# A change to a kernel

A Trainium2 kernel in raw Bass. Each change is traced through the code before it is run; then its result is given, and at the end why.

## The inputs

From the reference program:

~~~python
D_MODEL = 1024
BATCH = 1
SEQ = 512
DEPTH = 1
RWKV_HEADS = 8
RWKV_HEAD_DIM = 64
RWKV_WIDTH = RWKV_HEADS * RWKV_HEAD_DIM
DECAY_LORA = 32
ICLR_LORA = 32
VRES_LORA = 32
GATE_LORA = 96
SGU_GROUPS = 4
SGU_WIDTH = 256
SGU_CHUNK = 128
CONV_WIDTH = 256
CONV_KERNEL = 31
N_BRANCHES = 3
OFF_R = 0
OFF_K = OFF_R + RWKV_WIDTH
OFF_V = OFF_K + RWKV_WIDTH
OFF_WL = OFF_V + RWKV_WIDTH
OFF_AL = OFF_WL + DECAY_LORA
OFF_GL = OFF_AL + ICLR_LORA
RWKV_COLS = OFF_GL + GATE_LORA
OFF_SGU = RWKV_COLS
OFF_CONV = OFF_SGU + 2 * SGU_WIDTH
OFF_GATE = OFF_CONV + 2 * CONV_WIDTH
IN_COLS = OFF_GATE + N_BRANCHES * D_MODEL
OFF_VRES = IN_COLS
N_EXPERTS = 32
N_GROUPS = 4
EXPERTS_PER_GROUP = N_EXPERTS // N_GROUPS
TOP_K = 2
D_EXPERT = 512
EXPERT_BLOCK = 256
ALPHA = (2 * DEPTH) ** 0.25
BETA = (8 * DEPTH) ** -0.25
LN_EPS = 1e-5
GN_EPS = 64e-5
kernel_name = 'hybrid_rwkv7_sgu_conformer_grouped_moe'
~~~

The reference program's inputs, by name, type and shape:

~~~text
x: float32 [1, 512, 1024]
w_in_first: float32 [1024, 5792]
w_in_rest: float32 [0, 1024, 5824]
rwkv_mu: float32 [1, 1696]
rwkv_mu_vres: float32 [0, 32]
rwkv_w0: float32 [1, 512]
rwkv_w_up: float32 [1, 32, 512]
rwkv_a0: float32 [1, 512]
rwkv_a_up: float32 [1, 32, 512]
rwkv_g_up: float32 [1, 96, 512]
rwkv_v0: float32 [0, 512]
rwkv_v_up: float32 [0, 32, 512]
rwkv_k_k: float32 [1, 512]
rwkv_k_a: float32 [1, 512]
rwkv_r_k: float32 [1, 8, 64]
rwkv_gn_g: float32 [1, 512]
rwkv_gn_b: float32 [1, 512]
rwkv_w_o: float32 [1, 512, 1024]
sgu_ln_g: float32 [1, 256]
sgu_ln_b: float32 [1, 256]
sgu_w: float32 [1, 4, 128, 128]
sgu_b: float32 [1, 4, 128]
sgu_w_o: float32 [1, 256, 1024]
conv_dw: float32 [1, 31, 256]
conv_db: float32 [1, 256]
conv_ln_g: float32 [1, 256]
conv_ln_b: float32 [1, 256]
conv_w_o: float32 [1, 256, 1024]
w_out: float32 [1, 1024, 1024]
ln1_g: float32 [1, 1024]
ln1_b: float32 [1, 1024]
router_w: float32 [1024, 32]
router_b: float32 [32]
moe_w_gate: float32 [1, 32, 1024, 512]
moe_w_up: float32 [1, 32, 1024, 512]
moe_w_down: float32 [1, 32, 512, 1024]
ln2_g: float32 [1, 1024]
ln2_b: float32 [1, 1024]
~~~

## The kernel

This version passes the check below. Parts that the changes do not touch are left out, as marked.

~~~python
from contextlib import ExitStack
import numpy as np
import concourse.bass as bass
from concourse import mybir
F32 = mybir.dt.float32
I32 = mybir.dt.int32
U32 = mybir.dt.uint32
ALU = mybir.AluOpType
ACT = mybir.ActivationFunctionType
AX_X = mybir.AxisListType.X
ADD, SUB, MUL, MAX = ALU.add, ALU.subtract, ALU.mult, ALU.max
P = 128
T, D = 512, 1024
KT = D // P
TT = T // P
HD = 64
RW = 512
HP = RW // P
LORA_W, LORA_A, LORA_G = 32, 32, 96
SGU = 256
CONV, TAPS = 256, 31
OFF_WL = 3 * RW
OFF_GL = OFF_WL + LORA_W + LORA_A
OFF_SGU = OFF_GL + LORA_G
OFF_CONV = OFF_SGU + 2 * SGU
OFF_GATE = OFF_CONV + 2 * CONV
ALPHA = 2 ** 0.25
LN_EPS, GN_EPS = 1e-5, 64e-5
DECAY_SCALE = float(np.exp(-0.5))
N_EXP, GROUPS, TOPK, FE = 32, 4, 2, 512
PER_GROUP = N_EXP // GROUPS
SLOTS = 64
MORE = T * TOPK // SLOTS - 1
PASSES = N_EXP + MORE + 1
GU = KT * 2 * FE
WD = FE // P * D
CHUNK = 2 * 2 * FE
NCH = (GU + WD) // CHUNK
BIG = 1e30
MU, W0, A0, KK_, KA_, RK_, GNG, GNB, CDB, CLG, CLB, CDW = 0, 14, 18, 22, 26, 30, 34, 38, 42, 44, 46, 48
N_PAR = CDW + 2 * TAPS
CONSTS = {}
def constant_table():
    i, j = np.arange(P)[:, None], np.arange(P)[None, :]
    same64, same16 = i // 64 == j // 64, i // 16 == j // 16
    ic, jc = i % HD, np.arange(HD)[None, :]
    blocks = {
        "ident": i == j,
        "within16": same16 & (j < i),
        "within16T": same16 & (i < j),
        "across16": same64 & ~same16 & (j < i),
        "beforeT": ic < jc,
        "uptoT": ic <= jc,
        "head_ones": same64,
        "ident_twice": (i % 64) == np.arange(64)[None, :],
        "ones": np.ones((P, P), bool),
        "earlier": i < j,
        "slot_iota": j % SLOTS + 0 * i,
        "iota": np.arange(64)[None, :] + np.zeros((P, 1)),
        "expert_left": N_EXP - np.arange(N_EXP)[None, :] + np.zeros((P, 1)),
        "group_left": GROUPS - np.arange(GROUPS)[None, :] + np.zeros((P, 1)),
        "token": np.arange(P)[:, None] + P * np.arange(TT)[None, :],
        "half": np.arange(P)[:, None] // SLOTS,
    }
    at, parts = 0, []
    for name, b in blocks.items():
        CONSTS[name] = (at, b.shape[1])
        at += b.shape[1]
        parts.append(b.astype(np.float32))
    return np.ascontiguousarray(np.concatenate(parts, 1))
TABLE = constant_table()
FILL = {"prep": 14, "turned": 2, "scores": 4, "solve": 1, "chain": 1, "y": 3, "mean": 3, "var": 0}
CHUNKS = T // HD
PER_PAIR = (3 * D // P // HP) * KT
FILL["var"] = PER_PAIR - sum(v * {"chain": CHUNKS - 1, "solve": 6}.get(k, 1) for k, v in FILL.items())
GATE_TILES = 3 * D // P
assert FILL["var"] >= 0
def column_tiles():
    tiles = [(OFF_CONV + P * i, P) for i in range(4)]
    tiles += [(OFF_SGU + SGU + P * i, P) for i in range(2)]
    tiles += [(OFF_SGU + P * i, P) for i in range(2)]
    tiles += [(OFF_WL, LORA_W + LORA_A), (OFF_GL, LORA_G)]
    g = 0
    for hp in range(HP):
        tiles += [(RW * n + P * hp, P) for n in range(3)]
        tiles += [(OFF_GATE + P * (g + i), P) for i in range(GATE_TILES // HP)]
        g += GATE_TILES // HP
    return tiles
TILES = column_tiles()
RING = 4
V_TILES = (4, 5)
def phase_after(tile):
    if tile < 4:
        return tile + 1
    if tile < 6:
        return 8
    return tile + 3
class Gates:
    def __init__(self):
        self.done = 0
    def step(self, n):
        first = self.done
        self.done += n
        return range(first, self.done)
def phase_of_gate(g):
    per = GATE_TILES // HP
    return 12 + (3 + per) * (g // per) + 3 + g % per
def tile_of_phase(ph):
    return ph if ph < 4 else (4 if ph < 8 else ph - 2)
def program(nc, x_tok, xT, w_in, par, table, lora, rows, sgu_b, sgu_wT, w_o, w_out, router_w, zeros, w_gu, w_down, out):
    with ExitStack() as ctx:
        def sb(name, shape, dt=F32):
            return ctx.enter_context(nc.sbuf_tensor(name, shape, dt))
        def sem(name):
            return ctx.enter_context(nc.semaphore(name))
        const = sb("const", [P, TABLE.shape[1]])
        par_sb = sb("par_sb", [P, N_PAR + 8])
        lora_sb = sb("lora_sb", [P, 2, RW])
        xT_sb = sb("xT_sb", [P, KT, T])
        ring = sb("ring", [P, RING, KT, P])
        gates = sb("gates", [P, GATE_TILES, T])
# ... lines 122 to 127 left out
        ARENA = 23700
        arena = sb("arena", [P, ARENA])
        proj = ctx.enter_context(nc.psum_tensor("proj", [P, 2, T], F32))
        bank = ctx.enter_context(nc.psum_tensor("bank", [P, 6, T], F32))
        def C(name):
            at, n = CONSTS[name]
            return const[:, at:at + n]
        def par_col(c):
            return par_sb[:, c:c + 1]
        CLG_S, GNG_S, EPS_CONV, EPS_GN = N_PAR, N_PAR + 2, N_PAR + 6, N_PAR + 7
        class Cut:
            def __init__(self, base):
                self.at = base
            def __call__(self, n, **split):
                v = arena[:, self.at:self.at + n]
                self.at += n
                assert self.at <= ARENA, self.at
                return v.rearrange(split["r"], **split["k"]) if split else v
# ... lines 146 to 148 left out
        PADDED = T + TAPS - 1
        conv_in = cut(2 * PADDED, r="p (i t) -> p i t", k=dict(i=2))
        conv_acc = cut(2 * T, r="p (i t) -> p i t", k=dict(i=2))
        conv_sq = cut(2 * T, r="p (i t) -> p i t", k=dict(i=2))
        conv_rs = cut(T)
        sgu_u = cut(2 * T, r="p (i t) -> p i t", k=dict(i=2))
        sgu_v = cut(TT * SGU, r="p (c d) -> p c d", k=dict(c=TT))
        sgu_w = cut(4 * P, r="p (g q) -> p g q", k=dict(g=4))
# ... lines 157 to 164 left out
        iclr, decay = cut(T), cut(T)
        kk, sq = cut(T), cut(T)
        v_, cum, kh, inv, norm, kkn = (cut(T) for _ in range(6))
# ... lines 168 to 170 left out
        carry = cut(T)
        KS, VS = (slice(0, HD), slice(HD, P)), (slice(HD, P), slice(0, HD))
        def per_chunk(n):
            return cut(8 * n, r="p (h j n) -> p h j n", k=dict(h=2, j=TT))
        X0, Y0, Y1, Y2 = (per_chunk(P) for _ in range(4))
        V, AK = (per_chunk(HD) for _ in range(2))
        BR, KR = (per_chunk(P) for _ in range(2))
        L16, L16T, LX, ZT = (per_chunk(P) for _ in range(4))
        E, ET = (arena[:, at:at + 2 * T].rearrange("p (h j n) -> p h j n", h=2, j=TT) for at in (8 * T, 10 * T))
# ... lines 180 to 186 left out
        wo_sb = cut(8 * D, r="p (k n) -> p k n", k=dict(k=8))
# ... lines 188 to 191 left out
        x1 = ring[:, :, :, :].rearrange("p s k c -> p s (k c)")
        ln_rows = xT_sb[:, :, :].rearrange("p k t -> p (k t)").rearrange("p (i d) -> p i d", i=4)
# ... lines 194 to 212 left out
        def late(where, flat, n):
            at = place[where]
            place[where] += n
            return flat[:, at:at + n]
        rw_sb = late("lora", lora_flat, KT * N_EXP).rearrange("p (k e) -> p k e", k=KT)
        rb_sb = late("lora", lora_flat, N_EXP)
        scores = late("lora", lora_flat, TT * N_EXP).rearrange("p (c e) -> p c e", c=TT)
# ... lines 220 to 229 left out
        assert place["raw"] <= 2 * (T + 1)
        x1_dram = nc.dram_tensor("x1_rows", (T * 2, D // 2), F32).ap()
        y_dram = nc.dram_tensor("y_rows", (PASSES * SLOTS, D), F32).ap()
        s_const, s_par, s_x, s_small, s_lnrows, s_sgub = map(sem, ["const_in", "par_in", "xT_in", "sgu_par_in", "ln_rows_in", "sgu_bias_in"])
        s_win = [sem(f"ring_in{i}") for i in range(RING)]
        s_proj = sem("proj_done")
        s_projfree = sem("proj_read")
# ... lines 237 to 239 left out
        s_masked = sem("sgu_w_masked")
        s_convin, s_pads = sem("conv_in_ready"), sem("pads_zeroed")
        s_scaled = sem("gains_scaled")
        s_convacc, s_convsum, s_convsq, s_convvar, s_convn = map(sem, ["conv_acc", "conv_sum", "conv_sq", "conv_var", "conv_norm"])
        s_convout = sem("conv_out_ready")
        s_vln, s_mix, s_sguout = map(sem, ["v_normed", "mixed_in_psum", "sgu_out_ready"])
        s_early = sem("early_done")
# ... lines 247 to 249 left out
        s_z, s_iclr, s_decay = map(sem, ["z_in_psum", "iclr_ready", "decay_ready"])
        s_sq, s_ss, s_pr, s_bs, s_ch = map(sem, ["kk_squared", "kk_norm_psum", "rk_product", "bonus_psum", "channels_ready"])
        s_v = sem("v_ready")
        s_tr, s_tma, s_tmd = map(sem, ["turned", "turned_out_act", "turned_out_dve"])
# ... lines 254 to 256 left out
        s_zero, s_cumlog, s_cum = sem("zeros_set"), sem("decay_logs_summed"), sem("decay_products_ready")
        s_cm, s_ce = sem("chain_psum"), sem("chain_out")
        s_ymm, s_y, s_mu, s_yc, s_var, s_out = map(sem, ["y_psum", "y_out", "y_mean", "y_centred", "y_var", "pair_done"])
        s_wo, s_wout, s_xtok = map(sem, ["w_o_in", "w_out_in", "x_tok_in"])
        s_mm3, s_mread, s_m3, s_merged = map(sem, ["branches_psum", "branches_read", "products_ready", "merged_ready"])
        s_mx, s_pre = sem("mixed_psum"), sem("residual_added")
        s_x1, s_st = sem("x1_ready"), sem("stored")
# ... lines 264 to 275 left out
        block = ctx.enter_context(nc.Block())
        @block.sync
        def _(sp):
            sp.dma_start(const[:, :], table).then_inc(s_const, 16)
            wv = w_in.rearrange("(k p) c -> p k c", p=P)
            for n, (c0, w) in enumerate(TILES):
                if n >= RING:
                    sp.wait_ge(s_proj, phase_after(n - RING))
                sp.dma_start(ring[:, n % RING, :, 0:w], wv[:, :, c0:c0 + w]).then_inc(s_win[n % RING], 16)
                if n == 0:
                    for k in range(0, KT, 4):
                        sp.dma_start(xT_sb[:, k:k + 4, :], xT[:, k:k + 4, :]).then_inc(s_x, 16)
            for q in range(N_EXP, PASSES):
                sp.dma_start(y_dram[q * SLOTS:(q + 1) * SLOTS, :], zeros).then_inc(s_ypad, 16)
            sp.wait_ge(s_proj, phase_after(len(TILES) - 1))
            sp.dma_start(x1, x_tok.rearrange("(c p) d -> p c d", p=P)).then_inc(s_xtok, 16)
            sp.dma_start(ln_rows, rows[:, 2 * SGU:2 * SGU + 4 * D].partition_broadcast(P).rearrange("p a (i d) -> p (a i) d", i=4)).then_inc(s_lnrows, 16)
            sp.wait_ge(s_dm, 18 * HP)
            sp.dma_start(wo_sb, w_o.rearrange("(k p) n -> p k n", p=P)).then_inc(s_wo, 16)
            sp.wait_ge(s_out, HP)
            sp.dma_start(rw_sb[:, :, :], router_w.rearrange("(k p) e -> p k e", p=P)).then_inc(s_rw, 16)
            sp.dma_start(rb_sb[:, :], rows[:, 2 * SGU + 4 * D:].partition_broadcast(P).rearrange("p a e -> p (a e)")).then_inc(s_rw, 16)
            sp.dma_start(wout_sb, w_out.rearrange("(k p) n -> p k n", p=P)).then_inc(s_wout, 16)
            def chunk_src(e, c):
                n = c * CHUNK
                return w_gu[e, :, n:n + CHUNK] if n < GU else w_down[e, :, n - GU:n - GU + CHUNK]
            def load(b, c, e):
                sp.dma_start(w_set[b][:, c * CHUNK:(c + 1) * CHUNK], chunk_src(e, c)).then_inc(s_w[b][c], 16)
            sp.wait_ge(s_m3, KT)
            for c in range(NCH):
                load(0, c, 0)
            for c in range(TT):
                sp.wait_ge(s_x1, c + 1)
                sp.dma_start(x1_dram.rearrange("(t h) d -> t (h d)", h=2)[c * P:(c + 1) * P, :], x1[:, c, :]).then_inc(s_x1st, 16)
            sp.wait_ge(s_mx, 2 * TT)
            for c in range(NCH):
                load(1, c, 1)
            with sp.Fori(1, N_EXP // 2) as i:
                for b in range(2):
                    for c in range(NCH):
                        sp.wait_ge(s_used, i * (2 * NCH) + (b - 2) * NCH + c + 1)
                        e = sp.snap(i * 2 + b, min_val=0, max_val=N_EXP - 1)
                        n = c * CHUNK
                        src = w_gu[bass.ds(e, 1), :, n:n + CHUNK] if n < GU else w_down[bass.ds(e, 1), :, n - GU:n - GU + CHUNK]
                        sp.dma_start(w_set[b][:, n:n + CHUNK], src.rearrange("a p n -> (a p) n")).then_inc(s_w[b][c], 16)
            sp.wait_ge(s_tab, 3)
            more = sp.value_load(more_i[0:1, 0:1], min_val=0, max_val=MORE)
            with sp.If(more > 0):
                with sp.Fori(0, more) as i:
                    e = sp.value_load(more_exp[0:1, bass.ds(i, 1)], min_val=0, max_val=N_EXP - 1)
                    for c in range(NCH):
                        sp.wait_ge(s_used, i * NCH + (N_EXP - 1) * NCH + c + 1)
                        n = c * CHUNK
                        src = w_gu[bass.ds(e, 1), :, n:n + CHUNK] if n < GU else w_down[bass.ds(e, 1), :, n - GU:n - GU + CHUNK]
                        sp.dma_start(w_set[0][:, n:n + CHUNK], src.rearrange("a p n -> (a p) n")).then_inc(s_w[0][c], 16)
            for c in range(TT):
                sp.wait_ge(s_x2, c + 1)
                sp.dma_start(out[c * P:(c + 1) * P, :], x1[:, c, :]).then_inc(s_st, 16)
            sp.wait_ge(s_st, 16 * TT)
        @block.gpsimd
        def _(pool):
            pool.dma_start(sgu_w, sgu_wT).then_inc(s_small, 16)
            pool.dma_start(sgu_ln, rows[:, 0:2 * SGU].partition_broadcast(P).rearrange("p a (i d) -> p (a i) d", i=2)).then_inc(s_small, 16)
            for g in range(4):
                pool.dma_start(sgu_bias[HD * (g % 2):HD * (g % 2) + HD, g // 2, :],
# ... lines 341 to 382 left out
            def gather(p):
                pool.tensor_copy(idx_now[:, 0:1], idx_tab[:, bass.ds(p, 1)]).then_inc(s_idx, 1)
                pool.wait_ge(s_idx, p + 1)
                pool.sem_inc(s_begun, 1)
                pool.indirect_dma_start(xe, None, x1_dram, bass.IndirectOffsetOnAxis(ap=idx_now[:, 0:1], axis=0),
                                        bounds_check=last_half_row, oob_is_err=False).then_inc(s_xe, 16)
# ... lines 389 to 409 left out
        def _(act):
            act.dma_start(par_sb[:, 0:N_PAR], par).then_inc(s_par, 16)
            act.dma_start(lora_sb[:, :, :], lora).then_inc(s_par, 16)
            state_ = {"phase": 0, "raw": 0, "seq": 0}
            def take(out, func, rows_=P, **kw):
                ph = state_["phase"]
                act.wait_ge(s_proj, ph + 1)
                n = SGU if 4 <= ph < 8 else T
                act.activation(out, proj[0:rows_, ph % 2, 0:n], func, **kw).then_inc(s_projfree, 1)
                state_["phase"] += 1
            def take_raw(rows_=P):
                n = state_["raw"]
                if n == 0:
                    act.wait_ge(s_pads, 2)
                if n >= 2:
                    act.wait_ge(s_rawfree, n - 1)
                ph = state_["phase"]
                act.wait_ge(s_proj, ph + 1)
                act.activation(raw[0:rows_, n % 2, 1:T + 1], proj[0:rows_, ph % 2, :], ACT.Copy).then_inc(s_projfree, 1)
                state_["phase"] += 1
                state_["raw"] += 1
# ... lines 431 to 437 left out
                take(sgu_u[:, i, :], ACT.Gelu)
            take_raw(LORA_W + LORA_A)
            take_raw(LORA_G)
            act.wait_ge(s_vstat, 1)
            act.activation(sgu_rs, sgu_rs, ACT.Sqrt).then_inc(s_vroot, 1)
            act.wait_ge(s_lora, 2)
            act.activation(wl_al[0:LORA_W, :], wl_al[0:LORA_W, :], ACT.Tanh).then_inc(s_th, 1)
            act.activation(gl[0:LORA_G, :], gl[0:LORA_G, :], ACT.Sigmoid).then_inc(s_th, 1)
            act.wait_ge(s_scaled, 1)
            act.wait_ge(s_convvar, 1)
            act.activation(conv_rs, bank[:, 1, :], ACT.Sqrt, bias=par_col(EPS_CONV)).then_inc(s_convroot, 1)
            for i in range(2):
                act.wait_ge(s_convn, i + 1)
                act.wait_ge(s_scaled, 1)
                act.activation(conv_out[:, i, :], conv_sq[:, i, :], ACT.Silu, bias=par_col(CLB + i),
                               scale=par_col(CLG_S + i)).then_inc(s_convout, 1)
            act.wait_ge(s_early, 1)
            gate = Gates()
            def evac_gates(n):
                for mm in gate.step(n):
                    if mm % KT == KT - 1:
                        g = mm // KT
                        assert state_["phase"] == phase_of_gate(g)
                        take(gates[:, g, :], ACT.Sigmoid)
            for hp in range(HP):
                act.wait_ge(s_z, hp + 1)
                act.activation(decay, bank[:, 0, :], ACT.Sigmoid, bias=par_col(W0 + hp)).then_inc(s_decay, 1)
                act.activation(iclr, bank[:, 1, :], ACT.Sigmoid, bias=par_col(A0 + hp)).then_inc(s_iclr, 1)
                take_raw()
                act.wait_ge(s_cumlog, hp + 1)
                act.activation(cum, inv, ACT.Exp, scale=-DECAY_SCALE)
                act.activation(inv, inv, ACT.Exp, scale=DECAY_SCALE).then_inc(s_cum, 1)
                take_raw()
                take_raw()
                act.wait_ge(s_ss, hp + 1)
                act.activation(norm, bank[:, 2, :], ACT.Sqrt).then_inc(s_norm, 1)
# ... lines 474 to 483 left out
                def out(stage, *copies):
                    for g in range(2):
                        act.wait_ge(s_dm, 18 * hp + 2 * (stage - 1) + g + 1)
                        for dst, b in copies:
                            d = dst(g)
                            n = d.shape[-1]
                            ins = act.activation(d, bank[:, 3 * g + b, 0:TT * n].rearrange("p (j n) -> p j n", j=TT), ACT.Copy)
                        ins.then_inc(s_da, 1)
# ... lines 492 to 517 left out
            def one_pass(p):
                act.wait_ge(s_hp, p + 1)
                act.activation(h_silu, bank[:, 0, 0:FE // 2], ACT.Silu).then_inc(s_silu, 1)
                act.wait_ge(s_yp, p + 1)
                act.activation(y_e, bank[:, 1, :], ACT.Copy, scale=gate_tab[:, bass.ds(p, 1)]).then_inc(s_ye, 1)
                act.wait_ge(s_ye, p + 1)
                act.sem_inc(s_yfree, 1)
                dst = y_dram.rearrange("(q s) (h d) -> q h s d", s=SLOTS, h=2)
                for h in range(2):
                    act.dma_start(dst[bass.ds(p, 1), h, :, :].rearrange("q s d -> (q s) d"), y_e[SLOTS * h:SLOTS * h + SLOTS, :]).then_inc(s_yst, 16)
                act.wait_ge(s_yst, p * 32 + 32)
# ... lines 529 to 538 left out
        def _(dve):
            seq = {"n": 0, "raw": 0}
            def then(ins):
                seq["n"] += 1
                ins.then_inc(s_dve, 1)
                dve.wait_ge(s_dve, seq["n"])
            dve.wait_ge(s_par, 32)
            dve.tensor_scalar(par_sb[:, CLG_S:CLG_S + 2], par_sb[:, CLG:CLG + 2], CONV ** 0.5, None, MUL)
            dve.memset(par_sb[:, EPS_CONV:EPS_CONV + 1], CONV * LN_EPS)
# ... lines 548 to 552 left out
            for i in range(2):
                dve.tensor_tensor(conv_in[:, i, TAPS - 1:PADDED], conv_val[:, i, :], conv_gate[:, i, :], MUL).then_inc(s_convin, 1)
            dve.wait_ge(s_convin, 2)
            for tap in range(TAPS):
                for i in range(2):
                    src, w = conv_in[:, i, tap:tap + T], par_col(CDW + TAPS * i + tap)
                    if tap >= 1:
                        dve.wait_ge(s_convacc, 2 * tap + i - 1)
                    if tap == 0:
                        ins = dve.tensor_scalar(conv_acc[:, i, :], src, w, par_col(CDB + i), MUL, ADD)
                    else:
                        ins = dve.scalar_tensor_tensor(conv_acc[:, i, :], src, w, conv_acc[:, i, :], MUL, ADD)
                    ins.then_inc(s_convacc, 1)
            def shift(dst, mu, rows_=P, done=None):
                n = seq["raw"]
                seq["raw"] += 1
                ph = 10 + n if n < 2 else 12 + (3 + GATE_TILES // HP) * ((n - 2) // 3) + (n - 2) % 3
                dve.wait_ge(s_projfree, ph + 1)
                now, before = raw[0:rows_, n % 2, 1:T + 1], raw[0:rows_, n % 2, 0:T]
                then(dve.tensor_tensor(dst, before, now, SUB))
                dve.scalar_tensor_tensor(dst, dst, par_sb[0:rows_, MU + mu:MU + mu + 1], now, MUL, ADD).then_inc(s_rawfree, 1)
# ... lines 574 to 585 left out
            then(ins)
            dve.wait_ge(s_small, 32)
            then(dve.tensor_tensor(sgu_v, sgu_v, sgu_ln[:, 0:1, :].broadcast_to([P, TT, SGU]), MUL))
            dve.tensor_tensor(sgu_v, sgu_v, sgu_ln[:, 1:2, :].broadcast_to([P, TT, SGU]), ADD).then_inc(s_vln, 1)
            shift(wl_al[0:LORA_W + LORA_A, :], 12, LORA_W + LORA_A)
            shift(gl[0:LORA_G, :], 13, LORA_G)
            dve.wait_ge(s_rawfree, 2)
            dve.sem_inc(s_lora, 2)
            dve.wait_ge(s_convsum, 1)
            for i in range(2):
                ins = dve.scalar_tensor_tensor(conv_acc[:, i, :], bank[:, 0, :], -1.0 / CONV, conv_acc[:, i, :], MUL, ADD)
            then(ins)
            for i in range(2):
                dve.tensor_tensor(conv_sq[:, i, :], conv_acc[:, i, :], conv_acc[:, i, :], MUL).then_inc(s_convsq, 1)
            dve.wait_ge(s_convroot, 1)
            then(dve.reciprocal(conv_rs, conv_rs))
            for i in range(2):
                dve.tensor_tensor(conv_sq[:, i, :], conv_acc[:, i, :], conv_rs, MUL).then_inc(s_convn, 1)
            dve.wait_ge(s_mix, 1)
            dve.wait_ge(s_sgub, 64)
            dve.wait_ge(s_projfree, 10)
            for i in range(2):
# ... lines 608 to 610 left out
            then(ins)
            dve.tensor_tensor(sgu_out[:, :, :], sgu_mix, sgu_u, MUL).then_inc(s_early, 1)
            dve.wait_ge(s_early, 1)
            dve.wait_ge(s_convout, 2)
            dve.wait_ge(s_const, 16)
            chunked = "p (c n) -> p c n"
            then(dve.memset(carry, 1.0))
            then(dve.memset(carry[:, ::HD], 0.0))
            for hp in range(HP):
                dve.wait_ge(s_decay, hp + 1)
                dve.tensor_tensor_scan(inv, carry, decay, 0.0, MUL, ADD).then_inc(s_cumlog, 1)
                shift(r_, 0 + hp)
                shift(k_, 4 + hp)
                dve.wait_ge(s_rawfree, 2 + 3 * hp + 2)
                then(dve.tensor_scalar(kk, k_, par_col(KK_ + hp), None, MUL))
                dve.tensor_tensor(sq, kk, kk, MUL).then_inc(s_sq, 1)
                dve.wait_ge(s_iclr, hp + 1)
                then(dve.tensor_scalar(kh, iclr, 1.0, par_col(KA_ + hp), SUB, MUL))
                then(dve.scalar_tensor_tensor(kh, kh, 1.0, k_, ADD, MUL))
                dve.scalar_tensor_tensor(kkn, r_, par_col(RK_ + hp), kh, MUL, MUL).then_inc(s_pr, 1)
# ... lines 631 to 654 left out
                def mask(name, n=P):
                    at = CONSTS[name][0]
                    return const[:, at:at + n].unsqueeze(1).broadcast_to([P, 2 * TT, n])
                def both(t):
                    return t.rearrange("p h j n -> p (h j) n")
                def spread(src, name, dst):
                    return dve.tensor_tensor(both(dst).rearrange("p u (c n) -> p u c n", c=2), src.unsqueeze(2).broadcast_to([P, 2 * TT, 2, HD]),
                                             mask(name).rearrange("p u (c n) -> p u c n", c=2), MUL)
# ... lines 663 to 675 left out
                def stage(n, f):
                    for g in range(2):
                        dve.wait_ge(s_dm, 18 * hp + 2 * (n - 1) + g + 1)
                        f(g, lambda b, n=P: bank[:, 3 * g + b, 0:TT * n].rearrange("p (j n) -> p j n", j=TT)).then_inc(s_dd, 1)
                def grow(g, b):
                    return dve.tensor_tensor(ZT[:, g], ZT[:, g], b(2), ADD)
                def grow_and_keep(g, b):
                    grow(g, b)
                    return dve.tensor_copy(L16T[:, g], b(1))
# ... lines 685 to 695 left out
                def maps(n, g, dst, own):
                    src = bank[:, 3 * g + 1:3 * g + 3, :].rearrange("p c (j w n) -> p w j c n", j=TT, w=2)[:, n]
                    return dve.tensor_tensor(dst[:, g].rearrange("p j (c n) -> p j c n", c=2), src, own.rearrange("p (j c n) -> p j c n", j=TT, c=2), ADD)
# ... lines 699 to 747 left out
            def bc(name, shape, n=None):
                v = C(name) if n is None else C(name)[:, 0:n]
                return v.unsqueeze(1).broadcast_to([P, shape, n or CONSTS[name][1]])
            NG = TT * GROUPS
# ... lines 752 to 779 left out
            KC = TOPK * TT
            hot_f = hot[:, :, :, :].rearrange("p k c e -> p (k c) e")
            work = rt[0].rearrange("p (n e) -> p n e", n=KC)
            GATE_, RANK, QUOT, EXP_, BASE, PASS_, POS, TMP, FLAG = range(2, 11)
            def picked(dst, row):
                then(dve.tensor_tensor(work, hot_f, row, MUL))
                then(dve.tensor_reduce(small[:, dst, :], work, AX_X, ADD))
# ... lines 787 to 802 left out
            EXTRA, INCL, FIRST, ZERO = range(4)
# ... lines 804 to 843 left out
            def one_pass(p, tokens_only=False):
                dve.wait_ge(s_hp, p + 1)
                dve.wait_ge(s_silu, p + 1)
                dve.tensor_tensor(h_e, h_silu, bank[:, 0, FE // 2:FE], MUL).then_inc(s_h, 1)
                turned(p + 1)
                dve.wait_ge(s_hTp, p + 1)
                dve.tensor_copy(hT, bank[:, 3, 0:FE // 2].rearrange("p (c s) -> p c s", c=2)).then_inc(s_hT, 1)
            def turned(p):
                dve.wait_ge(s_xeTp, p + 1)
                dve.tensor_copy(xeT, bank[:, 2, :].rearrange("p (c s) -> p c s", c=4)).then_inc(s_xeT, 1)
# ... lines 854 to 860 left out
            for c in range(TT):
# ... lines 862 to 874 left out
                then(dve.tensor_tensor(x1[:, c, :], x1[:, c, :], ln_rows[:, 2, :], MUL))
                dve.tensor_tensor(x1[:, c, :], x1[:, c, :], ln_rows[:, 3, :], ADD).then_inc(s_x2, 1)
        @block.tensor
        def _(pe):
            st = {"phase": 0, "tile": 0}
            def open_phase():
                ph = st["phase"]
                st["phase"] += 1
                if ph >= 2:
                    pe.wait_ge(s_projfree, ph - 1)
                return ph % 2
            def tile_in():
                n = st["tile"]
                st["tile"] += 1
                pe.wait_ge(s_win[n % RING], 16 * (n // RING + 1))
                return n % RING
            def channels(w=P):
                slot, b = tile_in(), open_phase()
                for k in range(KT):
                    ins = pe.matmul(proj[0:w, b, :], ring[:, slot, k, 0:w], xT_sb[:, k, :], start=(k == 0), stop=(k == KT - 1))
                ins.then_inc(s_proj, 1)
            pe.wait_ge(s_x, 32)
            for _ in range(4):
                channels()
            slot = tile_in()
            tile_in()
            for c in range(TT):
                b = open_phase()
                for k in range(KT):
                    ins = pe.matmul(proj[:, b, 0:SGU], xT_sb[:, k, c * P:(c + 1) * P],
                                    ring[:, slot:slot + 2, k, :], start=(k == 0), stop=(k == KT - 1))
                ins.then_inc(s_proj, 1)
            for _ in range(2):
                channels()
            channels(LORA_W + LORA_A)
            channels(LORA_G)
            pe.wait_ge(s_vln, 1)
            pe.wait_ge(s_masked, 1)
            for g in range(4):
                for c in range(TT):
                    at = HD * (g % 2)
                    ins = pe.matmul(bank[at:at + HD, 2 + g // 2, c * P:(c + 1) * P], sgu_v[:, c, g * HD:(g + 1) * HD],
                                    sgu_w[:, g, :], start=True, stop=True)
            ins.then_inc(s_mix, 1)
            pe.wait_ge(s_const, 16)
            pe.wait_ge(s_convacc, 2 * TAPS)
            for i in range(2):
                ins = pe.matmul(bank[:, 0, :], C("ones"), conv_acc[:, i, :], start=(i == 0), stop=(i == 1))
            ins.then_inc(s_convsum, 1)
            pe.wait_ge(s_convsq, 2)
            for i in range(2):
                ins = pe.matmul(bank[:, 1, :], C("ones"), conv_sq[:, i, :], start=(i == 0), stop=(i == 1))
            ins.then_inc(s_convvar, 1)
            pe.wait_ge(s_early, 1)
            pe.wait_ge(s_convn, 2)
            gate = Gates()
            gate_at = {}
            def fill(n):
                for mm in gate.step(n):
                    k = mm % KT
                    if k == 0:
                        gate_at["slot"], gate_at["bank"] = tile_in(), open_phase()
                    ins = pe.matmul(proj[:, gate_at["bank"], :], ring[:, gate_at["slot"], k, :], xT_sb[:, k, :],
                                    start=(k == 0), stop=(k == KT - 1))
                    if k == KT - 1:
                        ins.then_inc(s_proj, 1)
            for hp in range(HP):
                ch = slice(P * hp, P * hp + P)
                if hp == 0:
                    pe.wait_ge(s_th, 2)
                    pe.wait_ge(s_par, 32)
                else:
                    pe.wait_ge(s_out, hp)
                pe.matmul(bank[:, 0, :], lora_sb[0:LORA_W, 0, ch], wl_al[0:LORA_W, :], start=True, stop=True)
                pe.matmul(bank[:, 1, :], lora_sb[LORA_W:LORA_W + LORA_A, 0, ch], wl_al[LORA_W:LORA_W + LORA_A, :],
                          start=True, stop=True).then_inc(s_z, 1)
                for _ in range(3):
                    channels()
                pe.wait_ge(s_sq, hp + 1)
                pe.matmul(bank[:, 2, :], C("head_ones"), sq, start=True, stop=True).then_inc(s_ss, 1)
                pe.wait_ge(s_pr, hp + 1)
                pe.matmul(bank[:, 3, :], C("head_ones"), kkn, start=True, stop=True).then_inc(s_bs, 1)
                fill(FILL["prep"])
                pe.wait_ge(s_ch, hp + 1)
# ... lines 959 to 977 left out
                def stage(acts, dves, products, more=0):
                    for g in range(2):
                        if acts:
                            pe.wait_ge(s_da, 8 * hp + 2 * (acts - 1) + g + 1)
                        if dves:
                            pe.wait_ge(s_dd, 18 * hp + 2 * (dves - 1) + g + 1)
                        for b, lhsT, rhs in products(g):
                            for j in range(TT):
                                ins = pe.matmul(bank[:, 3 * g + b, j * P:j * P + P], lhsT[:, j, :], rhs[:, j, :], start=True, stop=True)
                        ins.then_inc(s_dm, 1)
                    fill(more)
# ... lines 989 to 1021 left out
                for c in range(CHUNKS - 1):
                    for h in range(2):
                        if c == 0:
                            pe.wait_ge(s_dd, 18 * hp + 17 + h)
                        else:
                            pe.wait_ge(s_ce, 2 * (CHUNKS - 1) * hp + 2 * c - 1 + h)
                        pe.matmul(bank[KS[h], 0, HD * (c % 2):HD * (c % 2) + HD], gh[:, h, c // 2, HD * (c % 2):HD * (c % 2) + HD],
                                  state[:, c, h, :], start=True, stop=True).then_inc(s_cm, 1)
                    fill(FILL["chain"])
                pe.wait_ge(s_ce, 2 * (CHUNKS - 1) * (hp + 1))
                pe.wait_ge(s_out2, 2 * hp + 2)
                for c in range(CHUNKS):
# ... lines 1034 to 1039 left out
                pe.matmul(bank[:, 5, :], lora_sb[0:LORA_G, 1, ch], gl[0:LORA_G, :], start=True, stop=True)
                pe.matmul(bank[:, 4, :], C("head_ones"), y_, start=True, stop=True).then_inc(s_mu, 1)
                fill(FILL["mean"])
                pe.wait_ge(s_yc, hp + 1)
                pe.matmul(bank[:, 1, :], C("head_ones"), ysq, start=True, stop=True).then_inc(s_var, 1)
                fill(FILL["var"])
            pe.wait_ge(s_out, HP)
            pe.wait_ge(s_wo, 16)
            for m in range(KT):
                if m >= 2:
                    pe.wait_ge(s_m3, m - 1)
                parts = [(0, rwkv_out, 0, 4), (1, sgu_out, 4, 2), (2, conv_out, 6, 2)]
                for n, src, k0, nk in parts:
# ... lines 1053 to 1056 left out
            def mix(c):
                for i in range(2):
                    n = 2 * c + i
                    if n >= 2:
                        pe.wait_ge(s_pre, n - 1)
                    for k in range(KT):
                        if n == 0:
                            pe.wait_ge(s_merged, k + 1)
                        ins = pe.matmul(proj[:, n % 2, :], merged[:, k, c * P:(c + 1) * P], wout_sb[:, k, T * i:T * i + T],
                                        start=(k == 0), stop=(k == KT - 1))
                    ins.then_inc(s_mx, 1)
            def turn_x1(c):
                pe.wait_ge(s_x1, c + 1)
                if c >= 2:
                    pe.wait_ge(s_x1T, c - 1)
                for k in range(KT):
                    ins = pe.transpose(bank[:, 2 * (c % 2) + k // 4, P * (k % 4):P * (k % 4) + P], x1[:, c, k * P:(k + 1) * P], C("ident"))
                ins.then_inc(s_x1Tp, 1)
            def router(c):
                pe.wait_ge(s_x1T, c + 1)
                for k in range(KT):
                    ins = pe.matmul(bank[:, 4, c * N_EXP:(c + 1) * N_EXP], x1T[:, c % 2, k, :], rw_sb[:, k, :],
                                    start=(k == 0), stop=(k == KT - 1))
                if c == TT - 1:
                    ins.then_inc(s_scp, 1)
            pe.wait_ge(s_wout, 16)
            pe.wait_ge(s_projfree, st["phase"])
            mix(0)
            pe.wait_ge(s_m3, KT)
# ... lines 1086 to 1108 left out
            def turn(p):
                pe.wait_ge(s_xe, p * 16 + 16)
                pe.wait_ge(s_xeT, p)
                for c in range(4):
                    ins = pe.transpose(bank[:, 2, c * P:(c + 1) * P], xe[:, c * P:(c + 1) * P], C("ident"))
                ins.then_inc(s_xeTp, 1)
# ... lines 1115 to 1155 left out
def tiles_of(v):
    return v.reshape(-1, P).T
def kernel(**inputs):
# ... lines 1159 to 1163 left out
    for at, n in ((OFF_WL, LORA_W + LORA_A), (OFF_GL, LORA_G)):
# ... lines 1165 to 1195 left out
    for name, v in arrays.items():
        arrays[name] = v = np.ascontiguousarray(v)
        aps.append(nc.dram_tensor(name, v.shape, mybir.dt.from_np(v.dtype), kind="ExternalInput").ap())
    out = nc.dram_tensor("out", (T, D), F32, kind="ExternalOutput").ap()
# ... lines 1200 to 1203 left out
~~~

## The check

Each version is built for the chip and then run in the instruction-level simulator with its race detector on. The run must end, and the outputs must be finite and agree with the reference within bounds. A version can fail by a data race, a semaphore race, a deadlock, NaN or inf, wrong values, a read of memory that it has not written, or a refusal by the build. The simulator fills memory that was never written with NaN and refuses most reads of bytes that still belong to an earlier tile. The race detector takes semaphore waits and drains, with what follows from them, as order. Queue order serves between TensorE's matmuls and transposes, except in the row-tile case below; on another engine it does not order a compute instruction's write after an earlier compute instruction's read, whatever the distance. It also counts as data races, when nothing orders them, two engines on one PSUM bank and 32-partition quadrant, reads included; two matmuls from different row tiles of one tiling mode into one bank and quadrant; and two Pool instructions in which different Q7 cores both read or both write the same 16 partitions, the cores being counted from each operand's start partition. A wait on an engine's compute instruction covers its earlier compute instructions. Most reads of SBUF or PSUM bytes last written under another tensor's name are refused, padding included.

## Change 1, to the kernel above

~~~diff
--- before.py
+++ after.py
@@ -69,22 +69,24 @@
         parts.append(b.astype(np.float32))
     return np.ascontiguousarray(np.concatenate(parts, 1))
 TABLE = constant_table()
-FILL = {"prep": 14, "turned": 2, "scores": 4, "solve": 1, "chain": 1, "y": 3, "mean": 3, "var": 0}
+FILL = {"prep": 12, "turned": 2, "scores": 4, "solve": 1, "chain": 1, "y": 3, "mean": 3, "var": 0}
+EARLY_FILL = {"v_norm": 8, "conv_sum": 8, "conv_sq": 4, "conv_norm": 12}
 CHUNKS = T // HD
-PER_PAIR = (3 * D // P // HP) * KT
-FILL["var"] = PER_PAIR - sum(v * {"chain": CHUNKS - 1, "solve": 6}.get(k, 1) for k, v in FILL.items())
-GATE_TILES = 3 * D // P
-assert FILL["var"] >= 0
+GATE_TILES, EARLY = 3 * D // P, 4
+PAIR_GATES = (GATE_TILES - EARLY) // HP
+FILL["var"] = PAIR_GATES * KT - sum(v * {"chain": CHUNKS - 1, "solve": 6}.get(k, 1) for k, v in FILL.items())
+assert FILL["var"] >= 0 and sum(EARLY_FILL.values()) == EARLY * KT and (GATE_TILES - EARLY) % HP == 0
 def column_tiles():
     tiles = [(OFF_CONV + P * i, P) for i in range(4)]
     tiles += [(OFF_SGU + SGU + P * i, P) for i in range(2)]
     tiles += [(OFF_SGU + P * i, P) for i in range(2)]
     tiles += [(OFF_WL, LORA_W + LORA_A), (OFF_GL, LORA_G)]
-    g = 0
+    tiles += [(OFF_GATE + P * g, P) for g in range(EARLY)]
+    g = EARLY
     for hp in range(HP):
         tiles += [(RW * n + P * hp, P) for n in range(3)]
-        tiles += [(OFF_GATE + P * (g + i), P) for i in range(GATE_TILES // HP)]
-        g += GATE_TILES // HP
+        tiles += [(OFF_GATE + P * (g + i), P) for i in range(PAIR_GATES)]
+        g += PAIR_GATES
     return tiles
 TILES = column_tiles()
 RING = 4
@@ -103,10 +105,10 @@
         self.done += n
         return range(first, self.done)
 def phase_of_gate(g):
-    per = GATE_TILES // HP
-    return 12 + (3 + per) * (g // per) + 3 + g % per
-def tile_of_phase(ph):
-    return ph if ph < 4 else (4 if ph < 8 else ph - 2)
+    if g < EARLY:
+        return 12 + g
+    pair, n = divmod(g - EARLY, PAIR_GATES)
+    return 12 + EARLY + (3 + PAIR_GATES) * pair + 3 + n
 def program(nc, x_tok, xT, w_in, par, table, lora, rows, sgu_b, sgu_wT, w_o, w_out, router_w, zeros, w_gu, w_down, out):
     with ExitStack() as ctx:
         def sb(name, shape, dt=F32):
@@ -276,26 +278,31 @@
         block = ctx.enter_context(nc.Block())
         @block.sync
         def _(sp):
-            sp.dma_start(const[:, :], table).then_inc(s_const, 16)
             wv = w_in.rearrange("(k p) c -> p k c", p=P)
+            for k in range(0, KT, 2):
+                sp.dma_start(xT_sb[:, k:k + 2, :], xT[:, k:k + 2, :]).then_inc(s_x, 16)
+                for n in range(2):
+                    sp.dma_start(ring[:, n, k:k + 2, :], wv[:, k:k + 2, TILES[n][0]:TILES[n][0] + P]).then_inc(s_x, 16)
             for n, (c0, w) in enumerate(TILES):
+                if n < 2:
+                    continue
                 if n >= RING:
                     sp.wait_ge(s_proj, phase_after(n - RING))
                 sp.dma_start(ring[:, n % RING, :, 0:w], wv[:, :, c0:c0 + w]).then_inc(s_win[n % RING], 16)
-                if n == 0:
-                    for k in range(0, KT, 4):
-                        sp.dma_start(xT_sb[:, k:k + 4, :], xT[:, k:k + 4, :]).then_inc(s_x, 16)
+                if n == RING - 1:
+                    sp.dma_start(const[:, :], table).then_inc(s_const, 16)
             for q in range(N_EXP, PASSES):
                 sp.dma_start(y_dram[q * SLOTS:(q + 1) * SLOTS, :], zeros).then_inc(s_ypad, 16)
-            sp.wait_ge(s_proj, phase_after(len(TILES) - 1))
-            sp.dma_start(x1, x_tok.rearrange("(c p) d -> p c d", p=P)).then_inc(s_xtok, 16)
-            sp.dma_start(ln_rows, rows[:, 2 * SGU:2 * SGU + 4 * D].partition_broadcast(P).rearrange("p a (i d) -> p (a i) d", i=4)).then_inc(s_lnrows, 16)
             sp.wait_ge(s_dm, 18 * HP)
-            sp.dma_start(wo_sb, w_o.rearrange("(k p) n -> p k n", p=P)).then_inc(s_wo, 16)
+            for i in range(2):
+                sp.dma_start(wo_sb[:, :, T * i:T * i + T], w_o.rearrange("(k p) n -> p k n", p=P)[:, :, T * i:T * i + T]).then_inc(s_wo, 16)
             sp.wait_ge(s_out, HP)
             sp.dma_start(rw_sb[:, :, :], router_w.rearrange("(k p) e -> p k e", p=P)).then_inc(s_rw, 16)
             sp.dma_start(rb_sb[:, :], rows[:, 2 * SGU + 4 * D:].partition_broadcast(P).rearrange("p a e -> p (a e)")).then_inc(s_rw, 16)
             sp.dma_start(wout_sb, w_out.rearrange("(k p) n -> p k n", p=P)).then_inc(s_wout, 16)
+            sp.wait_ge(s_proj, phase_after(len(TILES) - 1))
+            sp.dma_start(x1, x_tok.rearrange("(c p) d -> p c d", p=P)).then_inc(s_xtok, 16)
+            sp.dma_start(ln_rows, rows[:, 2 * SGU:2 * SGU + 4 * D].partition_broadcast(P).rearrange("p a (i d) -> p (a i) d", i=4)).then_inc(s_lnrows, 16)
             def chunk_src(e, c):
                 n = c * CHUNK
                 return w_gu[e, :, n:n + CHUNK] if n < GU else w_down[e, :, n - GU:n - GU + CHUNK]
@@ -438,11 +445,21 @@
                 take(sgu_u[:, i, :], ACT.Gelu)
             take_raw(LORA_W + LORA_A)
             take_raw(LORA_G)
+            gate = Gates()
+            def evac_gates(n):
+                for mm in gate.step(n):
+                    if mm % KT == KT - 1:
+                        g = mm // KT
+                        assert state_["phase"] == phase_of_gate(g)
+                        take(gates[:, g, :], ACT.Sigmoid)
+            evac_gates(EARLY_FILL["v_norm"])
             act.wait_ge(s_vstat, 1)
             act.activation(sgu_rs, sgu_rs, ACT.Sqrt).then_inc(s_vroot, 1)
             act.wait_ge(s_lora, 2)
             act.activation(wl_al[0:LORA_W, :], wl_al[0:LORA_W, :], ACT.Tanh).then_inc(s_th, 1)
             act.activation(gl[0:LORA_G, :], gl[0:LORA_G, :], ACT.Sigmoid).then_inc(s_th, 1)
+            evac_gates(EARLY_FILL["conv_sum"])
+            evac_gates(EARLY_FILL["conv_sq"])
             act.wait_ge(s_scaled, 1)
             act.wait_ge(s_convvar, 1)
             act.activation(conv_rs, bank[:, 1, :], ACT.Sqrt, bias=par_col(EPS_CONV)).then_inc(s_convroot, 1)
@@ -451,23 +468,17 @@
                 act.wait_ge(s_scaled, 1)
                 act.activation(conv_out[:, i, :], conv_sq[:, i, :], ACT.Silu, bias=par_col(CLB + i),
                                scale=par_col(CLG_S + i)).then_inc(s_convout, 1)
+            evac_gates(EARLY_FILL["conv_norm"])
             act.wait_ge(s_early, 1)
-            gate = Gates()
-            def evac_gates(n):
-                for mm in gate.step(n):
-                    if mm % KT == KT - 1:
-                        g = mm // KT
-                        assert state_["phase"] == phase_of_gate(g)
-                        take(gates[:, g, :], ACT.Sigmoid)
             for hp in range(HP):
+                take_raw()
+                take_raw()
                 act.wait_ge(s_z, hp + 1)
                 act.activation(decay, bank[:, 0, :], ACT.Sigmoid, bias=par_col(W0 + hp)).then_inc(s_decay, 1)
                 act.activation(iclr, bank[:, 1, :], ACT.Sigmoid, bias=par_col(A0 + hp)).then_inc(s_iclr, 1)
-                take_raw()
                 act.wait_ge(s_cumlog, hp + 1)
                 act.activation(cum, inv, ACT.Exp, scale=-DECAY_SCALE)
                 act.activation(inv, inv, ACT.Exp, scale=DECAY_SCALE).then_inc(s_cum, 1)
-                take_raw()
                 take_raw()
                 act.wait_ge(s_ss, hp + 1)
                 act.activation(norm, bank[:, 2, :], ACT.Sqrt).then_inc(s_norm, 1)
@@ -566,7 +577,7 @@
             def shift(dst, mu, rows_=P, done=None):
                 n = seq["raw"]
                 seq["raw"] += 1
-                ph = 10 + n if n < 2 else 12 + (3 + GATE_TILES // HP) * ((n - 2) // 3) + (n - 2) % 3
+                ph = 10 + n if n < 2 else 12 + EARLY + (3 + PAIR_GATES) * ((n - 2) // 3) + (n - 2) % 3
                 dve.wait_ge(s_projfree, ph + 1)
                 now, before = raw[0:rows_, n % 2, 1:T + 1], raw[0:rows_, n % 2, 0:T]
                 then(dve.tensor_tensor(dst, before, now, SUB))
@@ -617,13 +628,13 @@
             then(dve.memset(carry, 1.0))
             then(dve.memset(carry[:, ::HD], 0.0))
             for hp in range(HP):
-                dve.wait_ge(s_decay, hp + 1)
-                dve.tensor_tensor_scan(inv, carry, decay, 0.0, MUL, ADD).then_inc(s_cumlog, 1)
                 shift(r_, 0 + hp)
                 shift(k_, 4 + hp)
                 dve.wait_ge(s_rawfree, 2 + 3 * hp + 2)
                 then(dve.tensor_scalar(kk, k_, par_col(KK_ + hp), None, MUL))
                 dve.tensor_tensor(sq, kk, kk, MUL).then_inc(s_sq, 1)
+                dve.wait_ge(s_decay, hp + 1)
+                dve.tensor_tensor_scan(inv, carry, decay, 0.0, MUL, ADD).then_inc(s_cumlog, 1)
                 dve.wait_ge(s_iclr, hp + 1)
                 then(dve.tensor_scalar(kh, iclr, 1.0, par_col(KA_ + hp), SUB, MUL))
                 then(dve.scalar_tensor_tensor(kh, kh, 1.0, k_, ADD, MUL))
@@ -886,15 +897,22 @@
             def tile_in():
                 n = st["tile"]
                 st["tile"] += 1
-                pe.wait_ge(s_win[n % RING], 16 * (n // RING + 1))
+                pe.wait_ge(s_win[n % RING], 16 * (n // RING + (n % RING >= 2)))
                 return n % RING
             def channels(w=P):
                 slot, b = tile_in(), open_phase()
                 for k in range(KT):
                     ins = pe.matmul(proj[0:w, b, :], ring[:, slot, k, 0:w], xT_sb[:, k, :], start=(k == 0), stop=(k == KT - 1))
                 ins.then_inc(s_proj, 1)
-            pe.wait_ge(s_x, 32)
-            for _ in range(4):
+            for k in range(KT):
+                if k % 2 == 0:
+                    pe.wait_ge(s_x, 48 * (k // 2 + 1))
+                for b in range(2):
+                    ins = pe.matmul(proj[:, b, :], ring[:, b, k, :], xT_sb[:, k, :], start=(k == 0), stop=(k == KT - 1))
+                    if k == KT - 1:
+                        ins.then_inc(s_proj, 1)
+            st["phase"], st["tile"] = 2, 2
+            for _ in range(2):
                 channels()
             slot = tile_in()
             tile_in()
@@ -908,25 +926,6 @@
                 channels()
             channels(LORA_W + LORA_A)
             channels(LORA_G)
-            pe.wait_ge(s_vln, 1)
-            pe.wait_ge(s_masked, 1)
-            for g in range(4):
-                for c in range(TT):
-                    at = HD * (g % 2)
-                    ins = pe.matmul(bank[at:at + HD, 2 + g // 2, c * P:(c + 1) * P], sgu_v[:, c, g * HD:(g + 1) * HD],
-                                    sgu_w[:, g, :], start=True, stop=True)
-            ins.then_inc(s_mix, 1)
-            pe.wait_ge(s_const, 16)
-            pe.wait_ge(s_convacc, 2 * TAPS)
-            for i in range(2):
-                ins = pe.matmul(bank[:, 0, :], C("ones"), conv_acc[:, i, :], start=(i == 0), stop=(i == 1))
-            ins.then_inc(s_convsum, 1)
-            pe.wait_ge(s_convsq, 2)
-            for i in range(2):
-                ins = pe.matmul(bank[:, 1, :], C("ones"), conv_sq[:, i, :], start=(i == 0), stop=(i == 1))
-            ins.then_inc(s_convvar, 1)
-            pe.wait_ge(s_early, 1)
-            pe.wait_ge(s_convn, 2)
             gate = Gates()
             gate_at = {}
             def fill(n):
@@ -938,9 +937,35 @@
                                     start=(k == 0), stop=(k == KT - 1))
                     if k == KT - 1:
                         ins.then_inc(s_proj, 1)
+            fill(EARLY_FILL["v_norm"])
+            pe.wait_ge(s_vln, 1)
+            pe.wait_ge(s_masked, 1)
+            for i in range(2):
+                for c in range(TT):
+                    for at in range(2):
+                        g = 2 * i + at
+                        ins = pe.matmul(bank[HD * at:HD * at + HD, 2 + i, c * P:(c + 1) * P], sgu_v[:, c, g * HD:(g + 1) * HD],
+                                        sgu_w[:, g, :], start=True, stop=True)
+            ins.then_inc(s_mix, 1)
+            fill(EARLY_FILL["conv_sum"])
+            pe.wait_ge(s_const, 16)
+            pe.wait_ge(s_convacc, 2 * TAPS)
+            for i in range(2):
+                ins = pe.matmul(bank[:, 0, :], C("ones"), conv_acc[:, i, :], start=(i == 0), stop=(i == 1))
+            ins.then_inc(s_convsum, 1)
+            fill(EARLY_FILL["conv_sq"])
+            pe.wait_ge(s_convsq, 2)
+            for i in range(2):
+                ins = pe.matmul(bank[:, 1, :], C("ones"), conv_sq[:, i, :], start=(i == 0), stop=(i == 1))
+            ins.then_inc(s_convvar, 1)
+            fill(EARLY_FILL["conv_norm"])
             for hp in range(HP):
                 ch = slice(P * hp, P * hp + P)
+                channels()
+                channels()
                 if hp == 0:
+                    pe.wait_ge(s_early, 1)
+                    pe.wait_ge(s_convn, 2)
                     pe.wait_ge(s_th, 2)
                     pe.wait_ge(s_par, 32)
                 else:
@@ -948,8 +973,7 @@
                 pe.matmul(bank[:, 0, :], lora_sb[0:LORA_W, 0, ch], wl_al[0:LORA_W, :], start=True, stop=True)
                 pe.matmul(bank[:, 1, :], lora_sb[LORA_W:LORA_W + LORA_A, 0, ch], wl_al[LORA_W:LORA_W + LORA_A, :],
                           start=True, stop=True).then_inc(s_z, 1)
-                for _ in range(3):
-                    channels()
+                channels()
                 pe.wait_ge(s_sq, hp + 1)
                 pe.matmul(bank[:, 2, :], C("head_ones"), sq, start=True, stop=True).then_inc(s_ss, 1)
                 pe.wait_ge(s_pr, hp + 1)
@@ -1044,8 +1068,9 @@
                 pe.matmul(bank[:, 1, :], C("head_ones"), ysq, start=True, stop=True).then_inc(s_var, 1)
                 fill(FILL["var"])
             pe.wait_ge(s_out, HP)
-            pe.wait_ge(s_wo, 16)
             for m in range(KT):
+                if m % 4 == 0:
+                    pe.wait_ge(s_wo, 16 * (m // 4 + 1))
                 if m >= 2:
                     pe.wait_ge(s_m3, m - 1)
                 parts = [(0, rwkv_out, 0, 4), (1, sgu_out, 4, 2), (2, conv_out, 6, 2)]
~~~

### Trace

1. Hunks in order.
 - Constants: FILL prep 14→12, a new EARLY_FILL, EARLY=4, PAIR_GATES=(24-4)/4=5; four gate tiles move ahead of the pairs.
 - phase_of_gate: remapped; tile_of_phase removed.
 - SP: first loads split into 12 DMAs on s_x (xT_sb quarters, ring slots 0 and 1 quarters); const load after tile 3; w_o split into two DMAs on s_wo; x1 and ln_rows loads moved later.
 - ACT: evac_gates moved up; two take_raw per pair moved before s_z.
 - DVE: shift's phase formula; the scan moved after sq.
 - PE: tile_in's count; first two tiles interleaved by k; SGU matmuls reordered; fills in the early part; two channels() before the pair's waits; s_wo waited in two parts.

2. Constants. FILL sum without var: 12+2+4+6·1+7·1+3+3=37, so var=40-37=3. EARLY_FILL: 8+8+4+12=32=4·8. Each assert holds. Gate 0 is phase 12, gate 3 phase 15; pair 0 channels are phases 16, 17, 18; gate 4 is 16+3=19. Pair 1 channels start at 12+4+8=24, and gate 9 gives 12+4+8+3=27. shift with n=2 gives 16, n=5 gives 24. These agree.

3. Tile order against phase_after: tile 10 (gate 0) gives 13, and phase 12 ends with s_proj=13. Tile 14 (pair 0, r) gives 17, phase 16. The map `tile + 3` holds for the longer list, whose length is unchanged at 10+4+4·(3+5)=46.

4. Ring counts. Tiles 0 and 1 no longer touch s_win. `16 * (n // RING + (n % RING >= 2))`: n=2 waits 16 on s_win[2]; n=4 waits 16 on s_win[0], its first increment; n=5 the same on slot 1; n=6 waits 32 on slot 2, its second. n=45 (slot 1) waits 16·11, and slot 1 receives n=5,...,45, which is 11 loads. Each slot has one load in flight, because the next waits on s_proj. Correct.

5. The opening matmuls. SP issues, per k pair, xT_sb[k:k+2], ring slot 0 and ring slot 1, with no wait between any of them:
 `sp.dma_start(xT_sb[:, k:k + 2, :], ...).then_inc(s_x, 16)` and `sp.dma_start(ring[:, n, k:k + 2, :], ...).then_inc(s_x, 16)`.
 Total 4·3·16=192. PE waits `pe.wait_ge(s_x, 48 * (k // 2 + 1))`: 48 at k=0, 96 at k=2, 144 at k=4, 192 at k=6.
 Does s_x≥48 mean that the first three DMAs have landed? All twelve can be in flight together on one semaphore. The Trainium skill's page "DMA: Bandwidth & Descriptors" says that each engine's part adds one as it finishes, that completion is not FIFO per issuing engine, and that with two DMAs in flight on one semaphore a prefix wait can pass before the earlier DMA has landed. So 48 may be composed of parts of DMAs 4 to 12 while part of xT_sb[:,0:2] is missing. The old code waited for 32 out of exactly 32, the full total. Here 48, 96 and 144 are intermediate counts that different increments can meet; only 192 is safe. The suspicion stands, and nothing later closes it, as the first wait is the first instruction of PE.

6. Is there an ordering that saves it? SP performs no wait between the issues until tile 4's `sp.wait_ge(s_proj, ...)`, which follows all twelve. The same queue gives no completion order. The finding holds.

7. s_wo: `for i in range(2): sp.dma_start(wo_sb[:, :, T * i:...]).then_inc(s_wo, 16)` without a wait between, and PE waits 16 at m=0 and 32 at m=4. Same shape: 16 can be met by a mix of both halves. It lies much later.

8. Two accumulations open together: proj banks 0 and 1, each with start at k=0 only. `proj` is [P, 2, T] of fp32, so a bank each. The zero regions are distinct. `st["phase"], st["tile"] = 2, 2` then resumes, and phase 2 waits s_projfree 1. Fine.

9. Early fills for deadlock. Gate 0, phase 12, waits s_projfree 11; ACT takes it before s_vstat. Gate 1, phase 13, waits 12. Gate 2, phase 14, starts in conv_sq and waits 13, which gate 0's take gives. Gate 3, phase 15, waits 14, from gate 1's take, which ACT does after s_lora. s_lora follows DVE's shifts at phases 10 and 11 and needs nothing of PE's later work. ACT's conv_sq step of 4 products takes no tile; conv_norm takes gates 2 and 3 after ACT's s_convn waits. convn needs convvar, issued before PE's conv_norm fill. No cycle.

10. Pair start. PE phases 16 and 17 wait 15 and 16. ACT take_raw n=2 waits s_rawfree 1, n=3 waits 2, n=4 waits 3. DVE shifts r_ and k_ (rawfree 3 and 4) before `dve.wait_ge(s_decay, hp + 1)`; PE sends s_z after the two channels. The third take_raw comes after s_cumlog, which the scan gives. PE's third channels waits projfree 17. Closed.

11. DVE moving r_, k_, kk and sq before s_decay: for hp≥1 it no longer inherits PE's s_out wait. sq's PE reader was signalled by s_ss, on the way to norm; the later readers' waits are in left-out lines, so nothing is concluded there.

12. SGU reorder: sixteen separate products with start=True, at partitions 0 and 64 of banks 2 and 3. sgu_v and sgu_w span 128 rows, so these are column tiles. The s_mix increment is on the last. Closed.

13. x1 and ln_rows still wait on the last s_proj, now after wout_sb; const lands after tile 3, with PE and DVE still waiting s_const 16.

14. Weighing: the prefix waits on s_x are met first, at PE's opening, independently of data; s_wo repeats the fault later. No deadlock was found in the printed lines. The forecast is a semaphore race at the s_x wait of 48; the remaining chance of a pass is that same-queue DMA increments are accepted as ordered.

Verdict before the run: it fails with a semaphore race (chance of passing: 21 in 100).

### Result

The version failed with a semaphore race.

~~~text
SemaphoreRace: PE (I-2228) waits for semaphore $102 xT_in >= 48, which can be met by SP (I-52) (incremented it to 16), SP (I-53) (incremented it to 32), SP (I-54) (incremented it to 48) and also by SP (I-61) (incremented it to 160), SP (I-62) (incremented it to 176), SP (I-63) (incremented it to 192): on hardware the wait may pass after either.
~~~

## Trying a fix

Step 5 found this fault: the message's 48 on xT_in is PE's k=0 wait, and I-61 to I-63, reaching 160, 176 and 192, are the k=6 loads. Each k pair needs its own semaphore. Step 7's s_wo prefix wait of 16 is the same slip and needs one per half.

~~~diff
--- before.py
+++ after.py
@@ -233,5 +233,6 @@
         x1_dram = nc.dram_tensor("x1_rows", (T * 2, D // 2), F32).ap()
         y_dram = nc.dram_tensor("y_rows", (PASSES * SLOTS, D), F32).ap()
-        s_const, s_par, s_x, s_small, s_lnrows, s_sgub = map(sem, ["const_in", "par_in", "xT_in", "sgu_par_in", "ln_rows_in", "sgu_bias_in"])
+        s_const, s_par, s_small, s_lnrows, s_sgub = map(sem, ["const_in", "par_in", "sgu_par_in", "ln_rows_in", "sgu_bias_in"])
+        s_x = [sem(f"xT_in{i}") for i in range(KT // 2)]
         s_win = [sem(f"ring_in{i}") for i in range(RING)]
         s_proj = sem("proj_done")
@@ -260,5 +261,6 @@
         s_cm, s_ce = sem("chain_psum"), sem("chain_out")
         s_ymm, s_y, s_mu, s_yc, s_var, s_out = map(sem, ["y_psum", "y_out", "y_mean", "y_centred", "y_var", "pair_done"])
-        s_wo, s_wout, s_xtok = map(sem, ["w_o_in", "w_out_in", "x_tok_in"])
+        s_wo = [sem(f"w_o_in{i}") for i in range(2)]
+        s_wout, s_xtok = map(sem, ["w_out_in", "x_tok_in"])
         s_mm3, s_mread, s_m3, s_merged = map(sem, ["branches_psum", "branches_read", "products_ready", "merged_ready"])
         s_mx, s_pre = sem("mixed_psum"), sem("residual_added")
@@ -281,7 +283,7 @@
             wv = w_in.rearrange("(k p) c -> p k c", p=P)
             for k in range(0, KT, 2):
-                sp.dma_start(xT_sb[:, k:k + 2, :], xT[:, k:k + 2, :]).then_inc(s_x, 16)
+                sp.dma_start(xT_sb[:, k:k + 2, :], xT[:, k:k + 2, :]).then_inc(s_x[k // 2], 16)
                 for n in range(2):
-                    sp.dma_start(ring[:, n, k:k + 2, :], wv[:, k:k + 2, TILES[n][0]:TILES[n][0] + P]).then_inc(s_x, 16)
+                    sp.dma_start(ring[:, n, k:k + 2, :], wv[:, k:k + 2, TILES[n][0]:TILES[n][0] + P]).then_inc(s_x[k // 2], 16)
             for n, (c0, w) in enumerate(TILES):
                 if n < 2:
@@ -296,5 +298,5 @@
             sp.wait_ge(s_dm, 18 * HP)
             for i in range(2):
-                sp.dma_start(wo_sb[:, :, T * i:T * i + T], w_o.rearrange("(k p) n -> p k n", p=P)[:, :, T * i:T * i + T]).then_inc(s_wo, 16)
+                sp.dma_start(wo_sb[:, :, T * i:T * i + T], w_o.rearrange("(k p) n -> p k n", p=P)[:, :, T * i:T * i + T]).then_inc(s_wo[i], 16)
             sp.wait_ge(s_out, HP)
             sp.dma_start(rw_sb[:, :, :], router_w.rearrange("(k p) e -> p k e", p=P)).then_inc(s_rw, 16)
@@ -907,5 +909,5 @@
             for k in range(KT):
                 if k % 2 == 0:
-                    pe.wait_ge(s_x, 48 * (k // 2 + 1))
+                    pe.wait_ge(s_x[k // 2], 48)
                 for b in range(2):
                     ins = pe.matmul(proj[:, b, :], ring[:, b, k, :], xT_sb[:, k, :], start=(k == 0), stop=(k == KT - 1))
@@ -1071,5 +1073,5 @@
             for m in range(KT):
                 if m % 4 == 0:
-                    pe.wait_ge(s_wo, 16 * (m // 4 + 1))
+                    pe.wait_ge(s_wo[m // 4], 16)
                 if m >= 2:
                     pe.wait_ge(s_m3, m - 1)
~~~

Each s_x[k // 2] receives exactly three increments of 16, so 48 is its full count; each s_wo[i] receives one of 16. No other load can meet those waits. Four more semaphores are needed, and a left-out use of either old name would break the build. The first fault may hide another: for hp of 1 or more, the DVE shifts into r_ and k_ no longer follow s_decay, so left-out readers could race. A pass is somewhat more likely. Chance of passing: 64 in 100.

The patched version passed the check.

The run confirms that four semaphores for the opening loads and two for the halves of `w_o` satisfy the check; no run tested the `s_wo` hunk alone, and the patched version was not run on a chip. The patch cures the fault: each wait now asks for the full total of its semaphore. The split loads stay in flight together, and four more semaphores are the price. The risk to `r_` and `k_` named in the forecast was not raised.

## Why change 1 failed

The rule is on the DMA page of the Trainium skill, and the check enforces it: engines finish independently, completion is not FIFO per issuing engine, and a prefix wait on a semaphore shared by DMAs in flight does not prove that the earlier ones have landed. The kernel before the change was protected because PE waited for the full total of `s_x`. On hardware the data can be wrong: the page reports stale partitions on trn2 from this pattern in one test program; this kernel on a chip is not run.

The trace in hindsight. The forecast before the run was right. Step 5 decided it, and step 6 checked that no SP wait intervenes. Step 3 misnames the tile list as longer, while its own count of 46 is the old length, 10+4·(3+6). Step 13 says that const lands after tile 3; its issue comes after that of tile 3's load, but parts of its data may land before parts of tile 3's. Step 7's second fault, the prefix wait on `s_wo`, was in the failing version but is not named by the message; the patched version removes it as well. Step 11 left open what left-out lines decide. The patched version leaves the fills, the pair order and the SGU order of steps 9, 10 and 12 unaltered, so the check raises nothing against them. Step 14's doubt, that same-queue increments might count as ordered, is settled against by the failing run.

To carry over. When a load is split into several DMAs issued without a wait between them, check that every wait on their shared semaphore counts each increment that is ordered neither after the wait nor after the increments that the wait counts. Where a wait is meant for one part alone, give that part its own semaphore.
